# A change to a kernel

A Trainium2 kernel in Tile for eight cores. Each change is traced through the code before it is run; then its result is given, and at the end why.

## The inputs

From the reference program:

~~~python
D_MODEL = 2048
BATCH = 1
SEQ = 256
DEPTH = 1
GRID_W = 64
HEAD_DIM = 128
NA_HEADS = 4
NA_WIN_R = 8
NA_WIN_C = 16
DA_HEADS = 4
DA_QK_DIM = 64
DA_V_DIM = 2 * DA_QK_DIM
DA_BLOCK = 128
GDN_HEADS = 8
GDN_DK = 128
GDN_DV = 128
GDN_CONV = 5
GDN_CHUNK = 64
N_BRANCHES = 3
FFN_HIDDEN = (((8 * D_MODEL + 2) // 3 + 255) // 256) * 256
RMS_EPS = 1e-6
NA_W = NA_HEADS * HEAD_DIM
DA_QK_W = DA_HEADS * 2 * DA_QK_DIM
DA_V_W = DA_HEADS * DA_V_DIM
GDN_K_W = GDN_HEADS * GDN_DK
GDN_V_W = GDN_HEADS * GDN_DV
GDN_CONV_CH = 2 * GDN_K_W + GDN_V_W
IN_SIZES = (NA_W, NA_W, NA_W, DA_QK_W, DA_QK_W, DA_V_W, GDN_K_W, GDN_K_W, GDN_V_W, GDN_V_W, 2 * GDN_HEADS, 2 * GDN_HEADS)
IN_WIDTH = sum(IN_SIZES)
kernel_name = "hybrid_natten_diffattn_gdn_block"
~~~

The reference program's inputs, by name, type and shape, before any split over the cores:

~~~text
x: bfloat16 [1, 256, 2048]
c: bfloat16 [1, 2048]
ada_w: bfloat16 [1, 2048, 12288]
ada_b: bfloat16 [1, 12288]
norm1_g: bfloat16 [1, 2048]
norm2_g: bfloat16 [1, 2048]
w_in: bfloat16 [1, 2048, 7200]
gate_w: bfloat16 [1, 2048, 6144]
gate_b: bfloat16 [1, 6144]
na_qnorm_g: bfloat16 [1, 128]
na_knorm_g: bfloat16 [1, 128]
na_rpb: bfloat16 [1, 4, 15, 31]
da_qnorm_g: bfloat16 [1, 64]
da_knorm_g: bfloat16 [1, 64]
da_lambda: bfloat16 [1, 4, 64]
da_subln_g: bfloat16 [1, 128]
gdn_conv_w: bfloat16 [1, 5, 3072]
gdn_a_log: bfloat16 [1, 2, 8]
gdn_dt_bias: bfloat16 [1, 2, 8]
gdn_norm_g: bfloat16 [1, 128]
w_branch_a: bfloat16 [1, 512, 2048]
w_branch_b: bfloat16 [1, 512, 2048]
w_branch_c: bfloat16 [1, 1024, 2048]
w_out: bfloat16 [1, 2048, 2048]
ffn_w1: bfloat16 [1, 2048, 5632]
ffn_w3: bfloat16 [1, 2048, 5632]
ffn_w2: bfloat16 [1, 5632, 2048]
~~~

## The kernel

This version passes the check below. Parts that the changes do not touch are left out, as marked.

~~~python
import math
import numpy as np
import ml_dtypes
from concourse import bass, mybir
BF = mybir.dt.bfloat16
F32 = mybir.dt.float32
A = mybir.AluOpType
F = mybir.ActivationFunctionType
RG = [list(range(8))]
ALL = ("core_a", "core_b", "hbm")
EPS = 1e-6
def input_shard_spec():
    return {k: (None, None, ALL) for k in ("w_branch_a", "w_branch_b", "w_branch_c", "w_out", "ffn_w1", "ffn_w3", "ffn_w2")}
def _consts():
    bf = ml_dtypes.bfloat16
    p = np.arange(128)
    i = np.arange(256)
    ident = np.eye(128)
    up = (p[:, None] <= p[None]).astype(float)
    lf = []
    for l in range(6):
        b = 1 << l
        r, c = p[:, None], p[None]
        lf.append(((r // (2 * b) == c // (2 * b)) & ((r // b) % 2 == 1) & ((c // b) % 2 == 0)).astype(float))
    half = lambda m: np.concatenate([m[:64, :64], m[64:, 64:]], axis=0)
# ... lines 26 to 30 left out
    for r in range(8):
# ... lines 32 to 34 left out
        if na:
            typ[r, :, 2] = 128 ** -0.5
            typ[r, :, 4] = 1.0
            mty[r] = 1.0 / 128
        else:
            typ[r, :64, 2] = 0.125
            typ[r, 64:, 3] = 0.125
# ... lines 42 to 44 left out
        for t in range(2):
            q = t * 128 + p
            if na:
                qc, kc = q % 64, i % 64
                st = np.clip(qc - 8, 0, 48)
                ok = (kc[None] >= st[:, None]) & (kc[None] < st[:, None] + 16)
                amask[r, :, t] = np.where(ok, 0.0, -1e9)
            else:
                amask[r, :, t] = -(2.0 ** (-2.0 * (r - 3))) * np.abs(q[:, None] - i[None])
    return ident.astype(bf), cst, typ, mty.astype(bf), amask.reshape(8, 128, 512).astype(bf)
class Plan:
    def __init__(self, pe):
        self.pe = pe
        self.now = 0.0
        self.chains = []
        self.fill = []
        self.done = {}
    def matmul(self, out, lhsT, rhs, **kw):
        n = 1
        for d in rhs.shape[1:]:
            n *= d
        self.now += max(n / 1950.0, 0.03)
        if kw.get("tile_position"):
            self.now += 0.01
        return self.pe.matmul(out, lhsT, rhs, **kw)
    def transpose(self, out, in_, identity):
        self.now += 0.07
        return self.pe.transpose(out, in_, identity)
    def spawn(self, gen, prio, after=0.0):
        self.chains.append([prio, len(self.chains), self.now + after, gen])
        self.chains.sort(key=lambda c: c[:2])
    def fin(self, name, after=0.0):
        self.done[name] = self.now + after
    def until(self, *names):
        while any(n not in self.done for n in names):
            yield 0.05
        t = max(self.done[n] for n in names) - self.now
        if t > 0:
            yield t
    def run(self):
        while self.chains or self.fill:
            c = next((c for c in self.chains if c[2] <= self.now + 1e-6), None)
            if c is not None:
                try:
                    c[2] = next(c[3]) + self.now
                except StopIteration:
                    self.chains.remove(c)
                continue
            if self.fill and self.fill[0][0] <= self.now + 1e-6:
                try:
                    next(self.fill[0][1])
                except StopIteration:
                    self.fill.pop(0)
                continue
            self.now = min([c[2] for c in self.chains] + [f[0] for f in self.fill[:1]])
def kernel(tc, ins, outs):
    nc = tc.nc
    idn_n, cst_n, typ_n, mty_n, amask_n = _consts()
    cons = dict(idn=nc.inline_tensor(idn_n, name="c_idn"), cst=nc.inline_tensor(cst_n, name="c_cst"),
                typ=nc.inline_tensor(typ_n, name="c_typ"), mty=nc.inline_tensor(mty_n, name="c_mty"),
                amask=nc.inline_tensor(amask_n, name="c_amask"))
    pids = (nc.sync.partition_id(), nc.scalar.partition_id(), nc.gpsimd.partition_id(), nc.vector.partition_id())
    with tc.sbuf_pool(name="keep", bufs=1) as K, tc.sbuf_pool(name="wts", bufs=1) as W, \
            tc.psum_pool(name="ps", bufs=8) as P:
        g = {}
        def kt(name, shape, dt=BF):
            g[name] = K.tile(shape, dt, name=name)
            return g[name]
        hT = kt("hT", [128, 16, 256])
        kt("modS", [128, 4], F32)
        kt("modG", [128, 8, 4], F32)
        kt("w4s", [128, 2, 32])
        kt("w4", [128, 8, 2, 32])
        kt("yaS", [128, 256])
        kt("yaG", [128, 8, 256])
        kt("ycS", [128, 256])
        kt("ycG", [128, 8, 256])
        g["mgS"] = [K.tile([128, 256], BF, name=f"mgS{c}") for c in range(2)]
        g["mgG"] = [K.tile([128, 8, 256], BF, name=f"mgG{c}") for c in range(2)]
        g["x2G"] = [K.tile([128, 8, 257], BF, name=f"x2G{c}") for c in range(2)]
        kt("ssS", [1, 256], F32)
        kt("ssG", [8, 256], F32)
        hv = [hT[:, 8 * c:8 * c + 8, :] for c in range(2)]
        g["gG"] = [t[:] for t in g["mgG"]] + [g["yaG"][:], g["ycG"][:]] + hv
        g["fG"] = [t[:].rearrange("p r c -> p (r c)")[:, 0:2048].rearrange("p (r c) -> p r c", r=8) for t in g["x2G"]]
        shared = [t[:] for t in [g["modG"], g["w4"], g["yaG"], g["ycG"]] + g["mgG"] + g["x2G"] + [g["ssG"], hT]]
        with tc.collective(replica_groups=RG, shared_outs=shared, sems=18) as cc:
            sems = list(cc.sems)
            def gather(dst, src, pat="R p c -> S p R c", **kw):
                s = sems.pop(0)
                inc = cc.remote_dma_broadcast_einops(dst, src, remote_sem=s, repeat=pat, **kw)
                cc.wait_inc(s, inc, acquire=[dst])
            E_ = mybir.EngineType
            with tc.manual_schedule(engines={E_.PE, E_.Activation, E_.SP, E_.Pool}):
                late = _body(tc, ins, outs, nc, K, W, P, gather, pids, cons, g)
            with tc.manual_schedule(engines={E_.PE, E_.Activation, E_.SP, E_.Pool, E_.DVE}):
                late()
def _body(tc, ins, outs, nc, K, W, P, gather, pids, cons, g):
    V, S, G, T, SP = nc.vector, nc.scalar, nc.gpsimd, nc.tensor, nc.sync
    pid, pida, pidg, pidv = pids
    hT = g["hT"]
    kt_view = lambda ap: ap.rearrange("(k p) c -> p k c", p=128)
    ds = lambda r, mul, base, n: bass.ds(r * mul + base, n)
    X = mybir.AxisListType.X
    def ps(shape, dt=F32):
        return P.tile(shape, dt, name="ps", tag="ps")
    def w8(name):
        return W.tile([128, 4608], BF, name=name, tag="w8", bufs=6)
    def wtile():
        return W.tile([128, 2816], BF, name="win", tag="win", bufs=8)
    idn = K.tile([128, 128], BF, name="idn")
    ident = idn[:]
    tri = K.tile([128, 2, 384], BF, name="tri")
    cst = K.tile([128, 896], BF, name="cst")
    TF = [tri[:, 0, 128:384], tri[:, 0, 0:256]]
    TB = [tri[:, 1, 128:384], tri[:, 1, 0:256]]
    LM = [cst[:, l * 128:l * 128 + 128] for l in range(6)]
    flip = cst[:, 768:896]
    vc = K.tile([16, 128], BF, name="vc")
    va = K.tile([32, 128], BF, name="va")
    vb = K.tile([8, 128], BF, name="vb")
    v2 = K.tile([16, 256], BF, name="v2")
    typ = K.tile([128, 8], F32, name="typ")
    mty = K.tile([128, 128], BF, name="mty")
    amask = K.tile([128, 2, 256], BF, name="amask")
    rpbt = K.tile([128, 2, 4, 64], BF, name="rpbt")
    lamt = K.tile([128, 2, 2, 64], BF, name="lamt")
    alog = K.tile([128, 2], BF, name="alog")
    dtb = K.tile([128, 2], BF, name="dtb")
    xo = K.tile([128, 2, 256], BF, name="xo")
    epsT = K.tile([128, 1], F32, name="epsT")
    scr = K.tile([1, 4], F32, name="scr")
    V.memset(epsT[:], EPS)
    V.memset(tri[:], 0.0)
    V.memset(tri[:, 0, 256:384], 1.0)
    V.memset(tri[:, 1, 0:128], 1.0)
    for t_ in (va, vb, v2):
        V.memset(t_[:], 0.0)
    S.dma_start(out=ident, in_=cons["idn"][:, :])
    S.dma_start(out=vc[:], in_=ins["c"][0].rearrange("(a b) -> a b", a=16))
    S.dma_start(out=v2[0:6, :], in_=ins["ada_b"][0].rearrange("(s c) -> s c", s=6)[:, ds(pida, 256, 0, 256)])
    S.dma_start(out=va[0:16, :], in_=ins["norm1_g"][0].rearrange("(a b) -> a b", a=16))
    S.preload_act_table_set("natural_log_exp_and_others")
    win = ins["w_in"][0]
    w4s, w4 = g["w4s"], g["w4"]
    G.dma_start(out=w4s[:], in_=win[ds(pidg, 256, 0, 256), 7168:7200].rearrange("(k p) c -> p k c", p=128))
    for s_ in range(3):
        G.dma_start(out=va[16 + 5 * s_:21 + 5 * s_, :], in_=ins["gdn_conv_w"][0][:, ds(pidg, 128, 1024 * s_, 128)])
    G.dma_start(out=alog[:], in_=ins["gdn_a_log"][0][:, ds(pidg, 1, 0, 1)].rearrange("a b -> (a b)").partition_broadcast(128))
    G.dma_start(out=dtb[:], in_=ins["gdn_dt_bias"][0][:, ds(pidg, 1, 0, 1)].rearrange("a b -> (a b)").partition_broadcast(128))
    G.dma_start(out=v2[6:9, :], in_=ins["gate_b"][0].rearrange("(s c) -> s c", s=3)[:, ds(pidg, 256, 0, 256)])
    G.dma_start(out=v2[9:10, :], in_=ins["norm2_g"][0:1, ds(pidg, 256, 0, 256)])
    gather(w4[:], w4s[:], "R p k c -> S p R k c")
    def late_smalls():
        G.dma_start(out=typ[:], in_=cons["typ"][ds(pidg, 1, 0, 1), :, :].rearrange("a p c -> p (a c)"))
        G.dma_start(out=lamt[:], in_=ins["da_lambda"][0].rearrange("(a b) c -> a b c", a=2).partition_broadcast(128))
        G.dma_start(out=vb[0:1, :], in_=ins["gdn_norm_g"][0:1, :])
        G.dma_start(out=vb[1:2, :], in_=ins["na_qnorm_g"][0:1, :])
        G.dma_start(out=vb[2:3, :], in_=ins["na_knorm_g"][0:1, :])
        for h_ in range(2):
            G.dma_start(out=vb[3:4, 64 * h_:64 * h_ + 64], in_=ins["da_qnorm_g"][0:1, :])
            G.dma_start(out=vb[4:5, 64 * h_:64 * h_ + 64], in_=ins["da_knorm_g"][0:1, :])
        G.dma_start(out=vb[5:6, :], in_=ins["da_subln_g"][0:1, :])
        G.dma_start(out=mty[:], in_=cons["mty"][ds(pidg, 1, 0, 1), :, :].rearrange("a p c -> p (a c)"))
        G.dma_start(out=amask[:].rearrange("p a b -> p (a b)"), in_=cons["amask"][ds(pidg, 1, 0, 1), :, :].rearrange("a p c -> p (a c)"))
        for qr in range(4):
            src = bass.AP(ins["na_rpb"], (pidg % 4) * 465 + (7 - qr) * 31 - 48, [[1, 64], [31, 4], [1, 64]])
            G.dma_start(out=rpbt[64 * (qr % 2):64 * (qr % 2) + 64, qr // 2, :, :], in_=src)
    flight = []
    sync_dep = mybir.DependencyInfo(mybir.DependencyClass.Sync, mybir.DependencyReason.DATA)
    def ld(out, in_):
        i_ = SP.dma_start(out=out, in_=in_)
        if len(flight) >= 6:
            tc.add_manual_dep(i_.ins, flight[-6].ins.name, sync_dep, reason="bounds the loads in flight")
        flight.append(i_)
    ada = kt_view(ins["ada_w"][0])
    gk = kt_view(ins["gate_w"][0])
    wk = kt_view(win)
    P3 = ((0, 3), (3, 6), (6, 9), (9, 12), (12, 16))
    P2 = tuple((a, a + 2) for a in range(0, 16, 2))
    PM = ((0, 3), (3, 6), (6, 9), (9, 12), (12, 14), (14, 16))
    def load_cols(name, src, pieces=P3):
        t = w8(name)
        v = t[:, 0:4096].rearrange("p (k c) -> p k c", k=16)
        for a, b in pieces:
            ld(v[:, a:b, :], src(a, b))
        return v
    load_ada = lambda sec, pieces=P3: load_cols(f"ada{sec}", lambda a, b: ada[:, a:b, ds(pid, 256, 2048 * sec, 256)], pieces)
    load_gate = lambda br, pieces=P3: load_cols(f"gate{br}", lambda a, b: gk[:, a:b, ds(pid, 256, 2048 * br, 256)], pieces)
    def load_win(colf, pieces=P3):
        v = wtile()[:, 0:2048].rearrange("p (k c) -> p k c", k=16)
        for a, b in pieces:
            ld(v[:, a:b, :], wk[:, a:b, bass.ds(colf, 128)])
        return v
    xin = ins["x"][0].rearrange("(t p) c -> p t c", p=128)
    x = [wtile()[:, 0:2048] for _ in range(2)]
    for t_ in range(2):
        for a in range(0, 2048, 1024):
            ld(x[t_][:, a:a + 1024], xin[:, t_, a:a + 1024])
    ada_sh1 = load_ada(0)
    ada_sc1 = load_ada(1)
    acol = lambda off: pid * 128 + (pid // 4) * 1024 + off
    w_g = [load_gate(0, P2)]
    w_k = load_win(pid * 128 + 4096)
    def w2at(r_, j):
        s_, n = divmod(r_, 3)
        return w2t[s_][:, 5 * n + j, :] if j < 5 else w2t[2][:, 10 + r_, :]
    def sig3(dst, tmp):
        S.activation(tmp, tmp, F.Exp, scale=-1.0)
        S.activation(tmp, tmp, F.Ln, bias=1.0)
        S.activation(dst, tmp, F.Exp, scale=-1.0)
    cT = ps([128, 16], BF)
    T.transpose(cT[:], vc[:], ident[0:16, 0:16])
    cc_ = K.tile([128, 16], F32, name="cc_")
    V.tensor_scalar(cc_[:], cT[:], -40.0, None, A.max)
    csg = K.tile([128, 16], F32, name="csg")
    cx = K.tile([128, 16], F32, name="cx")
    V.tensor_copy(cx[:], cc_[:])
    sig3(csg[:], cx[:])
    csil = K.tile([128, 16], BF, name="csil")
    V.tensor_tensor(csil[:], csg[:], cc_[:], A.mult)
    ssx = K.tile([128, 4], F32, name="ssx")
    rsx = K.tile([128, 2], F32, name="rsx")
    junk = hT[:].rearrange("p (t k) c -> p t (k c)", t=2)
    S.activation(junk[:, 0, :], x[0], F.Square, accum_out=ssx[:, 0:1])
    V.scalar_tensor_tensor(junk[:, 1, 0:1024], x[1][:, 0:1024], 1.0, x[1][:, 0:1024], A.mult, A.mult, accum_out=ssx[:, 1:2])
    S.activation(rsx[:, 0:1], ssx[:, 0:1], F.Ln, bias=epsT[:], scale=1.0 / 2048)
    S.activation(rsx[:, 0:1], rsx[:, 0:1], F.Exp, scale=-0.5)
    S.activation(junk[:, 1, 1024:2048], x[1][:, 1024:2048], F.Square, accum_out=ssx[:, 2:3])
    V.tensor_tensor(ssx[:, 3:4], ssx[:, 1:2], ssx[:, 2:3], A.add)
    S.activation(rsx[:, 1:2], ssx[:, 3:4], F.Ln, bias=epsT[:], scale=1.0 / 2048)
    S.activation(rsx[:, 1:2], rsx[:, 1:2], F.Exp, scale=-0.5)
    dg = [K.tile([128, 128], BF, name=f"dg{t_}") for t_ in range(2)]
    for t_ in range(2):
        V.tensor_scalar(dg[t_][:], ident, rsx[:, t_:t_ + 1], None, A.mult)
    def xtrans(t_):
        for k4 in range(4):
            pt = ps([128, 4, 128])
            for j in range(4):
                T.matmul(pt[:, j, :], x[t_][:, (4 * k4 + j) * 128:(4 * k4 + j + 1) * 128], dg[t_][:], start=True, stop=True)
            (S.copy if k4 % 2 else V.tensor_copy)(hT[:, 4 * k4:4 * k4 + 4, 128 * t_:128 * t_ + 128], pt[:])
    for t_ in range(2):
        V.tensor_copy(xo[:, t_, :], x[t_][:, ds(pidv, 256, 0, 256)])
    xtrans(0)
    xtrans(1)
    v2T = ps([128, 2, 16], BF)
    for j in range(2):
        T.transpose(v2T[:, j, :], v2[:, 128 * j:128 * j + 128], ident[0:16, 0:16])
    vv2 = K.tile([128, 2, 16], F32, name="vv2")
    V.tensor_copy(vv2[:], v2T[:])
    vaT = ps([128, 32], BF)
    T.transpose(vaT[:], va[:], ident[0:32, 0:32])
    vva = K.tile([128, 32], F32, name="vva")
    V.tensor_copy(vva[:], vaT[:])
    def ada_cols(wts, out_ps, o0):
        for j in range(2):
            for k in range(16):
                T.matmul(out_ps[:, o0 + j:o0 + j + 1], wts[:, k, 128 * j:128 * j + 128], csil[:, k:k + 1], start=k == 0, stop=k == 15)
    modS, modG = g["modS"], g["modG"]
    for n, wt in enumerate((ada_sh1, ada_sc1)):
        mp = [ps([128, 1]) for _ in range(2)]
        for k in range(16):
            for j in range(2):
                T.matmul(mp[j][:], wt[:, k, 128 * j:128 * j + 128], csil[:, k:k + 1], start=k == 0, stop=k == 15)
        for j in range(2):
            V.tensor_tensor(modS[:, 2 * n + j:2 * n + j + 1], mp[j][:], vv2[:, j, n:n + 1], A.add)
    SP.dma_start(out=scr[:], in_=modS[0:1, :])
    warm = ps([128, 512])
    for _ in range(8):
        T.matmul(warm[:], ident, x[0][:, 0:512], start=True, stop=True)
    gather(modG[:], modS[:])
    w_q = load_win(pid * 128 + 3072)
    ld(tri[:, :, 128:256], cons["cst"][:, 0:256].rearrange("p (a c) -> p a c", a=2))
    w_aq = load_win(acol(0))
    ld(cst[:], cons["cst"][:, 256:1152])
    w_ak = load_win(acol(512))
    w_v = load_win(pid * 128 + 5120)
    w_av = load_win(acol(1024))
    w_z = load_win(pid * 128 + 6144)
    w_g.append(load_gate(1))
    w_g.append(load_gate(2))
    t = w8("wbr")
    w_br = t[:, 0:4096].rearrange("p (k c) -> p k c", k=16)
    for wi, n, o in (("w_branch_a", 4, 0), ("w_branch_b", 4, 4), ("w_branch_c", 8, 8)):
        for h_ in range(0, n, 2):
            ld(w_br[:, o + h_:o + h_ + 2, :], kt_view(ins[wi][0])[:, h_:h_ + 2, :])
    ada_gt1 = load_ada(2, PM)
    w_o = load_cols("wout", lambda a, b: kt_view(ins["w_out"][0])[:, a:b, :], PM)
    w1v, w3v = kt_view(ins["ffn_w1"][0]), kt_view(ins["ffn_w3"][0])
    w13 = {}
    w13t = {}
    def load_w13(ks, lo, hi):
        for k in ks:
            if k not in w13t:
                w13t[k] = wtile()[:].rearrange("p (a w c) -> p a w c", a=2, w=2)
            v = w13t[k]
            for w_, src in enumerate((w1v, w3v)):
                ld(v[:, :, w_, lo:hi], src[:, k:k + 3:2, lo:hi])
            for a in range(2):
                w13[k + 2 * a] = v[:, a]
# ... lines 345 to 347 left out
    scb = K.tile([1, 8], BF, name="scb")
    def loads_after(t_):
        SP.dma_start(out=scb[:], in_=t_[0:1, 0:8])
    def loads_mid():
        loads_after(g["mgS"][1])
        load_w13((8, 12, 1, 5), 0, 384)
    w2 = ins["ffn_w2"][0].rearrange("(r h) c -> r h c", r=8)
    w2t = []
    def loads_end(t_):
        loads_after(t_)
        load_w13((9, 13), 0, 384)
        load_w13((0, 4, 8, 12, 1, 5, 9, 13), 384, 704)
        for s_, rs in enumerate(((0, 1, 2), (3, 4, 5), (6, 7))):
            t = w8(f"w2_{s_}")
            v = t[:].rearrange("p (k c) -> p k c", c=256)
            for n, r_ in enumerate(rs):
                for a, b in ((0, 3), (3, 5)):
                    ld(v[:, 5 * n + a:5 * n + b, :], w2[r_, 128 * a:128 * b, :].rearrange("(j p) c -> p j c", p=128))
            if s_ == 2:
                for q_ in range(4):
                    ld(v[:, 10 + q_, :], w2[:, 640 + 16 * q_:656 + 16 * q_, :])
            w2t.append(v)
        return load_ada(5, PM)
    late_smalls()
    g1s = K.tile([128, 8, 2], F32, name="g1s")
    V.scalar_tensor_tensor(g1s[:], modG[:, :, 2:4], 1.0, vva[:, 0:16].rearrange("p (a b) -> p a b", b=2), A.add, A.mult)
    for k in range(16):
        sc_, sh_ = g1s[:, k // 2, k % 2:k % 2 + 1], modG[:, k // 2, k % 2:k % 2 + 1]
        if k % 3 == 2:
            S.activation(hT[:, k, :], hT[:, k, :], F.Identity, bias=sh_, scale=sc_)
        else:
            V.tensor_scalar(hT[:, k, :], hT[:, k, :], sc_, sh_, A.mult, A.add)
    with tc.sbuf_pool(name="early", bufs=1) as E:
        _mix(tc, nc, E, K, ps, hT, sig3, gather, g, locals())
    def late_part():
        with tc.sbuf_pool(name="late", bufs=1, reuse_waits="tile") as L:
            mix = L.tile([128, 16, 128], BF, name="mix")
            mgG, x2G, gG, fG = (g[n] for n in ("mgG", "x2G", "gG", "fG"))
            gS = [L.tile([128, 256], BF, name=f"gS{j}") for j in range(6)]
            fS = [L.tile([128, 256], BF, name=f"fS{t}") for t in range(2)]
            x2S = [L.tile([128, 257], BF, name=f"x2S{c}") for c in range(2)]
            mp2 = ps([128, 8])
            mod2 = K.tile([128, 4, 2], F32, name="mod2")
            pxo = ps([128, 2, 256])
            for ct in range(2):
                for t_ in range(2):
                    T.matmul(pxo[:, ct, 128 * t_:128 * t_ + 128], xo[:, t_, 128 * ct:128 * ct + 128], ident, start=True, stop=True)
            xrT = L.tile([128, 2, 256], F32, name="xrT")
            S.copy(xrT[:], pxo[:])
            for n, (sec, wt) in enumerate(((2, ada_gt1), (4, ada_sc2), (3, ada_sh2))):
                ada_cols(wt, mp2, 2 * n)
                V.tensor_tensor(mod2[:, n, :], mp2[:, 2 * n:2 * n + 2], vv2[:, :, sec], A.add)
            s2g = K.tile([128, 2], F32, name="s2g")
            V.scalar_tensor_tensor(s2g[:], mod2[:, 1, :], 1.0, vv2[:, :, 9], A.add, A.mult)
            gs = K.tile([128, 2], F32, name="gs")
            V.tensor_tensor(gs[:], s2g[:], mod2[:, 0, :], A.mult)
            xrs = L.tile([128, 2, 256], F32, name="xrs")
            for ct in range(2):
                S.activation(xrs[:, ct, :], xrT[:, ct, :], F.Copy, scale=s2g[:, ct:ct + 1])
            for ct in range(2):
                V.tensor_copy(x2S[ct][:, 256:257], mod2[:, 2, ct:ct + 1])
            onc = L.tile([128, 1], BF, name="onc")
            V.memset(onc[:], 1.0)
            on8 = L.tile([8, 128], F32, name="on8")
            V.memset(on8[:], 1.0 / 2048)
            x2 = L.tile([128, 2, 256], F32, name="x2")
            pss = ps([1, 256])
            pwo = [ps([128, 256]) for _ in range(2)]
            def wo(ct, kp):
                for r_ in range(8):
                    T.matmul(pwo[ct][:], w_o[:, 2 * r_ + kp, 128 * ct:128 * ct + 128], mgG[kp][:, r_, :], start=kp == 0 and r_ == 0, stop=kp == 1 and r_ == 7)
            wo(0, 0)
            sqs = []
            for ct in range(2):
                if ct:
                    wo(ct, 0)
                wo(ct, 1)
                V.scalar_tensor_tensor(x2S[ct][:, 0:256], pwo[ct][:], gs[:, ct:ct + 1], xrs[:, ct, :], A.mult, A.add)
                V.scalar_tensor_tensor(x2[:, ct, :], pwo[ct][:], mod2[:, 0, ct:ct + 1], xrT[:, ct, :], A.mult, A.add)
                gather(x2G[ct][:], x2S[ct][:])
                sq = L.tile([128, 256], BF, name=f"xsq{ct}")
                S.activation(sq[:], x2[:, ct, :], F.Square)
                sqs.append(sq)
            ada_gt2 = loads_end(x2S[1])
            onf = L.tile([128, 128], F32, name="onf")
            V.memset(onf[:], 0.5)
            idf = L.tile([128, 128], F32, name="idf")
            V.tensor_copy(idf[:], ident)
            x2n = L.tile([128, 2, 256], F32, name="x2n")
            px = ps([128, 2, 256])
            for t_ in range(2):
                for ct in range(2):
                    T.transpose(px[:, t_, 128 * ct:128 * ct + 128], x2[:, ct, 128 * t_:128 * t_ + 128], idf[:])
            S.copy(x2n[:], px[:])
            for ct in range(2):
                T.matmul(pss[:], onc[:], sqs[ct][:], start=ct == 0, stop=ct == 1)
            ssS, ssG = g["ssS"], g["ssG"]
            V.tensor_copy(ssS[:], pss[:])
            gather(ssG[:], ssS[:], "R p c -> S (R p) c")
            pu = {}
            rb = L.tile([128, 256], F32, name="rb")
            def rb_calc():
                prb = ps([128, 256])
                T.matmul(prb[:], on8[:], ssG[:], start=True, stop=True)
                S.activation(rb[:], prb[:], F.Ln, bias=epsT[:])
                S.activation(rb[:], rb[:], F.Exp, scale=-0.5)
                S.preload_act_table_set("exp_and_others")
            def up(u, par):
                if u not in pu:
                    pu[u] = ps([128, 257])
                for r_ in range(8):
                    k = 2 * r_ + par
                    w = w13[k][:, u % 2, 128 * (u // 2):128 * (u // 2) + 128] if u < 10 else mix[:, k, :]
                    T.matmul(pu[u][:], w, x2G[par][:, r_, :], start=par == 0 and r_ == 0, stop=par == 1 and r_ == 7)
            def glu(j):
                n = 128 if j < 5 else 64
                bh = L.tile([128, 2], F32, name="bh", bufs=2)
                b2 = L.tile([128, 1], F32, name="b2", bufs=2)
                t1 = L.tile([128, 256], F32, name="t1", bufs=2)
                t3 = L.tile([128, 256], F32, name="t3", bufs=2)
# ... lines 468 to 471 left out
                else:
                    p1 = pu[10][:]
                    p3s = L.tile([64, 257], F32, name="p3s")
                    S.copy(p3s[:], p1[64:128, :])
                    p3 = p3s[:]
                    V.tensor_tensor(t1[0:64], p1[0:64, 0:256], rb[0:64], A.mult)
                    V.tensor_copy(bh[0:64, 0:1], p1[0:64, 256:257])
                V.tensor_scalar(bh[0:n, 1:2], bh[0:n, 0:1], 0.5, None, A.mult)
                th = L.tile([128, 256], F32, name="fth", bufs=2)
                S.activation(th[0:n], t1[0:n], F.Tanh, bias=bh[0:n, 1:2], scale=0.5)
                u1 = L.tile([128, 256], F32, name="fu", bufs=2)
                S.activation(u1[0:n], t1[0:n], F.Identity, bias=bh[0:n, 0:1])
                V.tensor_tensor(t3[0:n], p3[0:n, 0:256], rb[0:n], A.mult)
                V.tensor_copy(b2[0:n], p3[0:n, 256:257])
                V.scalar_tensor_tensor(u1[0:n], th[0:n], 1.0, u1[0:n], A.add, A.mult)
                V.scalar_tensor_tensor(gS[j][0:n], t3[0:n], b2[0:n], u1[0:n], A.add, A.mult)
                if j < 5:
                    gather(gG[j], gS[j][:])
                else:
                    gather(gG[j][:, 0:4, :], gS[j][0:64], "R (q p) c -> S (R p) q c", sizes={"q": 4})
            gt2b = L.tile([128, 256], F32, name="gt2b")
            dgt = [L.tile([128, 128], F32, name=f"dgt{ct}") for ct in range(2)]
            def last_gate():
                mpg = ps([128, 2])
                ada_cols(ada_gt2, mpg, 0)
                V.tensor_tensor(mod2[:, 3, :], mpg[:], vv2[:, :, 5], A.add)
                for ct in range(2):
                    V.tensor_scalar(dgt[ct][:], idf[:], mod2[:, 3, ct:ct + 1], None, A.mult)
            def last_gate_rows():
                pgt = ps([128, 256])
                for ct in range(2):
                    T.matmul(pgt[:, 128 * ct:128 * ct + 128], onf[:], dgt[ct][:], start=True, stop=True)
                S.copy(gt2b[:], pgt[:])
# ... lines 505 to 525 left out
            def down(t_, lo, hi, js):
                if (t_, lo) not in pds:
                    pds[t_, lo] = ps([128, 256])
                pd = pds[t_, lo]
                steps = [(j, r_) for rs in ((0, 1, 2), (3, 4, 5), (6, 7)) for j in js if j < 4 for r_ in rs]
                steps += [(j, r_) for j in js if j >= 4 for r_ in range(8 if j < 5 else 4)]
                for j, r_ in steps:
                    T.matmul(pd[:, lo:hi], gG[j][:, r_, 128 * t_:128 * t_ + 128], w2at(r_, j)[:, lo:hi], start=j == 0 and r_ == 0, stop=j == 5 and r_ == 3)
            def close(t_, lo, hi):
                fm = L.tile([128, 256], F32, name="fm", bufs=2)
                V.tensor_tensor(fm[:, lo:hi], pds[t_, lo][:, lo:hi], gt2b[:, lo:hi], A.mult)
                V.tensor_tensor(fS[t_][:, lo:hi], fm[:, lo:hi], x2n[:, t_, lo:hi], A.add)
                gather(fG[t_][:, :, lo:hi], fS[t_][:, lo:hi])
                if t_ == 0:
                    SP.dma_start(out=outv[0][0:64], in_=fG[0][0:64].rearrange("p r c -> p (r c)"))
# ... lines 541 to 554 left out
def _mix(tc, nc, E, K, ps, hT, sig3, gather, g, env):
    V, S, G, T = nc.vector, nc.scalar, nc.gpsimd, nc.tensor
    w4, typ, mty, amask, rpbt, lamt, alog, dtb, epsT, vva, vv2, vb = (
        env[k] for k in "w4 typ mty amask rpbt lamt alog dtb epsT vva vv2 vb".split())
    TF, TB, LM, flip, ident, pidv, X = (env[k] for k in "TF TB LM flip ident pidv X".split())
    w_k, w_q, w_v, w_aq, w_ak, w_av, w_z, w_g, w_br = (
        env[k] for k in "w_k w_q w_v w_aq w_ak w_av w_z w_g w_br".split())
    FL = Plan(T)
    def et(name, shape=(128, 256), dt=BF, bufs=1):
        return E.tile(list(shape), dt, name=name, tag=name, bufs=bufs)
    def projT(wt, pt):
        for k in range(16):
            T.matmul(pt, wt[:, k, :], hT[:, k, :], start=k == 0, stop=k == 15)
            yield
    ones = et("ones", (128, 128))
    V.memset(ones[:], 1.0)
    raw = [et(f"raw{s_}", (128, 260)) for s_ in range(3)]
    cd = [et(f"cd{s_}", (128, 5, 128)) for s_ in range(3)]
    for s_ in (1, 0, 2):
        V.memset(raw[s_][:], 0.0)
        for i_ in range(5):
            V.tensor_scalar(cd[s_][:, i_, :], ident, vva[:, 16 + 5 * s_ + i_:17 + 5 * s_ + i_], None, A.mult)
    ngb = vv2[:, :, 6:9]
    gth = {}
    def gate(b, ct):
        pg = ps([128, 256])
        for k in range(16):
            T.matmul(pg[:], w_g[b][:, k, 128 * ct:128 * ct + 128], hT[:, k, :], start=k == 0, stop=k == 15)
            yield
        xg = et("xg", dt=F32, bufs=2)
        V.tensor_scalar(xg[:], pg[:], ngb[:, ct, b:b + 1], -40.0, A.add, A.max)
        t_ = et(f"gth{b}{ct}")
        sig3(t_[:], xg[:])
        gth[b, ct] = t_
    lgp = [ps([128, 32]) for _ in range(2)]
    g00 = gate(0, 0)
    for k in range(16):
        for c in range(2):
            T.matmul(lgp[c][:], hT[:, k, 128 * c:128 * c + 128], w4[:, k // 2, k % 2, :], start=k == 0, stop=k == 15)
        next(g00)
    pk = ps([128, 256])
    lg = et("lg", (128, 2, 4), F32)
    for c in range(2):
        V.tensor_copy(lg[:, c, :], lgp[c][:].rearrange("p (g h) -> p g h", h=8)[:, :, bass.ds(pidv, 1)].rearrange("p g h -> p (g h)"))
    lnb = et("lnb", (128, 2, 2), F32)
    bx = et("bx", (128, 2, 2), F32)
    V.tensor_scalar(bx[:], lg[:, :, 0:2], -40.0, None, A.max)
    av = et("av_", (128, 2, 2), F32)
    V.tensor_tensor(av[:], lg[:, :, 2:4], dtb[:].unsqueeze(1).broadcast_to([128, 2, 2]), A.add)
    aab = et("aab", (128, 2, 2), F32)
    S.activation(aab[:], av[:], F.Abs)
    S.activation(aab[:], aab[:], F.Exp, scale=-1.0)
    nA = et("nA", (128, 2), F32)
    S.activation(nA[:], alog[:], F.Exp)
    S.activation(aab[:], aab[:], F.Ln, bias=1.0)
    S.activation(bx[:], bx[:], F.Exp, scale=-1.0)
    S.activation(bx[:], bx[:], F.Ln, bias=1.0)
    V.tensor_scalar(lnb[:], bx[:], -1.0, None, A.mult)
    sp_ = et("sp_", (128, 2, 2), F32)
    V.scalar_tensor_tensor(sp_[:], av[:], 0.0, aab[:], A.max, A.add)
    gg = et("gg", (128, 2, 2), F32)
    V.scalar_tensor_tensor(gg[:], sp_[:], -1.0, nA[:].unsqueeze(1).broadcast_to([128, 2, 2]), A.mult, A.mult)
    ghl = et("ghl", (128, 2, 2, 2))
    V.tensor_copy(ghl[:, :, :, 0], gg[:])
    V.tensor_tensor(ghl[:, :, :, 1], gg[:], ghl[:, :, :, 0], A.subtract)
    gB = et("gB", (128, 8, 128))
    V.tensor_copy(gB[:], ghl[:].rearrange("p c d h -> p (c d h)").unsqueeze(2).broadcast_to([128, 8, 128]))
    vbT = ps([128, 8], BF)
    T.transpose(vbT[:], vb[:], ident[0:8, 0:8])
    vvb = et("vvb", (128, 8), F32)
    g["vvb"] = vvb
    V.tensor_copy(vvb[:], vbT[:])
    gains = et("gains", (128, 4), F32)
    gt_ = et("gt_", (128, 2), F32)
    V.tensor_scalar(gt_[:], vvb[:, 3:5], typ[:, 1:2], None, A.mult)
    V.scalar_tensor_tensor(gt_[:], vvb[:, 1:3], typ[:, 0:1], gt_[:], A.mult, A.add)
    V.tensor_scalar(gains[:, 0:2], typ[:, 2:4], gt_[:, 0:1], None, A.mult)
    V.tensor_copy(gains[:, 2:3], gt_[:, 1:2])
    V.scalar_tensor_tensor(gains[:, 3:4], vvb[:, 5:6], typ[:, 1:2], typ[:, 0:1], A.mult, A.add)
    le = et("le", (128, 2), F32)
    lpr = et("lpr", (128, 2, 64), F32)
    V.tensor_tensor(lpr[:], lamt[:, :, 0, :], lamt[:, :, 1, :], A.mult)
    V.tensor_reduce(le[:], lpr[:], X, A.add)
    S.activation(le[:], le[:], F.Exp)
    cf = et("cf", (128, 2), F32)
    V.memset(cf[:], 1.0)
    V.tensor_tensor(cf[:, 1:2], le[:, 1:2], le[:, 0:1], A.subtract)
    V.scalar_tensor_tensor(cf[:, 1:2], cf[:, 1:2], -0.2, typ[:, 1:2], A.add, A.mult)
    next(g00, None)
    for _ in gate(0, 1):
        pass
    for _ in projT(w_k, pk[:]):
        pass
    V.tensor_copy(raw[1][:, 2:258], pk[:])
    T = FL
    def sigsteps(dst, xc, mul=None):
        S.activation(xc, xc, F.Exp, scale=-1.0)
        yield 0.45
        S.activation(xc, xc, F.Ln, bias=1.0)
        yield 0.45
        S.activation(dst, xc, F.Exp, scale=-1.0)
    def silu(dst, src, shape=(128, 256)):
        xc = et("xc", dt=F32, bufs=2)
        xs = et("xs", dt=F32, bufs=2)
        V.tensor_scalar(xc[:], src, -40.0, None, A.max)
        yield 0.6
        S.activation(xs[:], xc[:], F.Exp, scale=-1.0)
        yield 0.45
        S.activation(xs[:], xs[:], F.Ln, bias=1.0)
        yield 0.45
        S.activation(xs[:], xs[:], F.Exp, scale=-1.0)
        yield 0.45
        V.tensor_tensor(dst, xs[:], xc[:], A.mult)
    def qproj():
        pq = ps([128, 256])
        yield from projT(w_q, pq[:])
        S.copy(raw[0][:, 2:258], pq[:])
        FL.spawn(qkpath(0, "q"), 3, 0.7)
    vn = et("vn", (128, 2, 128))
    def vproj():
        pv = ps([128, 256])
        yield from projT(w_v, pv[:])
        S.copy(raw[2][:, 2:258], pv[:])
        FL.spawn(vconv(), 3, 0.7)
    def vconv():
        pcv = ps([128, 2, 128])
        for c in range(2):
            for i_ in range(5):
                T.matmul(pcv[:, c, :], raw[2][:, i_ + 128 * c:i_ + 128 * c + 128], cd[2][:, i_, :], start=i_ == 0, stop=i_ == 4)
        yield 0.2
        yield from silu(vn[:].rearrange("p a b -> p (a b)"), pcv[:].rearrange("p a b -> p (a b)"))
        FL.fin("vn", 0.6)
    apj = {}
    def aproj(nm, w):
        p_ = ps([128, 256])
        yield from projT(w, p_[:])
        apj[nm] = et(f"ap{nm}", dt=F32)
        S.copy(apj[nm][:], p_[:])
        apj[nm + "sq"] = et(f"asq{nm}")
        S.activation(apj[nm + "sq"][:], p_[:], F.Square)
        FL.fin("a" + nm, 0.9)
    avn = et("avn", (128, 2, 128))
    def avproj():
        pav = ps([128, 2, 128])
        for c in range(2):
            for k in range(16):
                T.matmul(pav[:, c, :], hT[:, k, 128 * c:128 * c + 128], w_av[:, k, :], start=k == 0, stop=k == 15)
                if k % 2:
                    yield
        S.copy(avn[:], pav[:])
        FL.fin("av", 0.6)
    z2 = et("z2")
    def zproj():
        pz = ps([128, 256])
        yield from projT(w_z, pz[:])
        def post():
            yield from silu(z2[:], pz[:])
            FL.fin("z", 0.6)
        FL.spawn(post(), 6, 0.2)
    def gate_late(b, ct):
        pg = ps([128, 256])
        for k in range(16):
            T.matmul(pg[:], w_g[b][:, k, 128 * ct:128 * ct + 128], hT[:, k, :], start=k == 0, stop=k == 15)
            yield
        def post():
            xg = et("xg", dt=F32, bufs=2)
            V.tensor_scalar(xg[:], pg[:], ngb[:, ct, b:b + 1], -40.0, A.add, A.max)
            yield 0.6
            t_ = et(f"gth{b}{ct}")
            yield from sigsteps(t_[:], xg[:])
            gth[b, ct] = t_
            FL.fin(f"g{b}{ct}", 0.5)
        FL.spawn(post(), 7, 0.2)
    bias = et("abias", (128, 2, 256))
    def attn_bias():
        pbi = ps([128, 512])
        T.matmul(pbi[:], flip, rpbt[:].rearrange("p a b c -> p (a b c)"), start=True, stop=True)
        yield 0.2
        V.scalar_tensor_tensor(bias[:].rearrange("p a b -> p (a b)"), pbi[:], typ[:, 0:1], amask[:].rearrange("p a b -> p (a b)"), A.mult, A.add)
        FL.fin("bias", 1.0)
    def attn():
        qm, akT = [], et("akT")
        for nm in ("q", "k"):
            yield from FL.until("a" + nm)
            spn = ps([128, 256])
            T.matmul(spn[:], mty[:], apj[nm + "sq"][:], start=True, stop=True)
            yield 0.2
            arn = et(f"rn2{nm}", dt=F32)
            S.activation(arn[:], spn[:], F.Ln, bias=epsT[:])
            yield 0.5
            S.activation(arn[:], arn[:], F.Exp, scale=-0.5)
            yield 0.5
            if nm == "k":
                V.scalar_tensor_tensor(akT[:], apj["k"][:], gains[:, 2:3], arn[:], A.mult, A.mult)
            else:
                for m in range(2):
                    o_ = et(f"aqT{m}")
                    V.scalar_tensor_tensor(o_[:], apj["q"][:], gains[:, m:m + 1], arn[:], A.mult, A.mult)
                    qm.append(o_)
        yield 0.6
        yield from FL.until("bias")
        pss, nmx, pr, sm, am = [], [], [], [], []
        def soft(t_):
            yield 0.2
            nmx = et(f"nmx{t_}", (128, 2), F32)
            V.tensor_reduce(nmx[:], pss[t_][:], X, A.max, negate=True)
            yield 0.9
            pr = et(f"pr{t_}", (128, 2, 256))
            sm = et(f"sm{t_}", (128, 2), F32)
            for m in range(2):
                S.activation(pr[:, m, :], pss[t_][:, m, :], F.Exp, bias=nmx[:, m:m + 1], accum_out=sm[:, m:m + 1])
                yield 0.5
            rc = et(f"rc{t_}", (128, 2), F32)
# ... lines 768 to 774 left out
        for t_ in range(2):
# ... lines 776 to 784 left out
        for t_ in range(2):
# ... lines 786 to 861 left out
    AT, PT, UF = {}, {}, []
    blk = (slice(0, 64), slice(64, 128))
    def gdn():
# ... lines 865 to 882 left out
        TU = [idc, idc]
        for l in range(6):
# ... lines 885 to 908 left out
            TU = [nt[:, :, d] for d in range(2)]
# ... lines 910 to 931 left out
        Z = {}
# ... lines 933 to 1005 left out
    yaG, ycG = g["yaG"], g["ycG"]
    def prod(b, ct):
        pb = ps([128, 256])
        ks = ((0, 4), (4, 8), (8, 16))[b]
        for k in range(*ks):
            src = yaG[:, k, :] if k < 8 else ycG[:, k - 8, :]
            T.matmul(pb[:], w_br[:, k, 128 * ct:128 * ct + 128], src, start=k == ks[0], stop=k == ks[1] - 1)
        return pb
# ... lines 1014 to 1030 left out
~~~

## The check

Each version is built for the chip and then run in the instruction-level simulator with its race detector on. The run must end, and the outputs must be finite and agree with the reference within bounds. A version can fail by a data race, a semaphore race, a deadlock, NaN or inf, wrong values, a read of memory that it has not written, or a refusal by the build. The simulator fills memory that was never written with NaN and refuses most reads of bytes that still belong to an earlier tile. Tile gives a tile its slot at its first write; tiles of one tag take their slots in the order in which the code first writes them, while other ready work may be reordered; a deadlock over slots is found when the kernel is built.

## Change 1, to the kernel above

~~~diff
--- before.py
+++ after.py
@@ -111,6 +111,7 @@
             g[name] = K.tile(shape, dt, name=name)
             return g[name]
         hT = kt("hT", [128, 16, 256])
+        kt("hL", [128, 16, 32])
         kt("modS", [128, 4], F32)
         kt("modG", [128, 8, 4], F32)
         kt("w4s", [128, 2, 32])
@@ -128,7 +129,7 @@
         g["gG"] = [t[:] for t in g["mgG"]] + [g["yaG"][:], g["ycG"][:]] + hv
         g["fG"] = [t[:].rearrange("p r c -> p (r c)")[:, 0:2048].rearrange("p (r c) -> p r c", r=8) for t in g["x2G"]]
         shared = [t[:] for t in [g["modG"], g["w4"], g["yaG"], g["ycG"]] + g["mgG"] + g["x2G"] + [g["ssG"], hT]]
-        with tc.collective(replica_groups=RG, shared_outs=shared, sems=18) as cc:
+        with tc.collective(replica_groups=RG, shared_outs=shared, sems=20) as cc:
             sems = list(cc.sems)
             def gather(dst, src, pat="R p c -> S p R c", **kw):
                 s = sems.pop(0)
@@ -237,10 +238,9 @@
             ld(v[:, a:b, :], wk[:, a:b, bass.ds(colf, 128)])
         return v
     xin = ins["x"][0].rearrange("(t p) c -> p t c", p=128)
-    x = [wtile()[:, 0:2048] for _ in range(2)]
-    for t_ in range(2):
-        for a in range(0, 2048, 1024):
-            ld(x[t_][:, a:a + 1024], xin[:, t_, a:a + 1024])
+    x = wtile()[0:32, 0:2048]
+    for a in range(0, 2048, 1024):
+        ld(x[:, a:a + 1024], ins["x"][0][ds(pid, 32, 0, 32), a:a + 1024])
     ada_sh1 = load_ada(0)
     ada_sc1 = load_ada(1)
     acol = lambda off: pid * 128 + (pid // 4) * 1024 + off
@@ -263,30 +263,22 @@
     sig3(csg[:], cx[:])
     csil = K.tile([128, 16], BF, name="csil")
     V.tensor_tensor(csil[:], csg[:], cc_[:], A.mult)
-    ssx = K.tile([128, 4], F32, name="ssx")
-    rsx = K.tile([128, 2], F32, name="rsx")
-    junk = hT[:].rearrange("p (t k) c -> p t (k c)", t=2)
-    S.activation(junk[:, 0, :], x[0], F.Square, accum_out=ssx[:, 0:1])
-    V.scalar_tensor_tensor(junk[:, 1, 0:1024], x[1][:, 0:1024], 1.0, x[1][:, 0:1024], A.mult, A.mult, accum_out=ssx[:, 1:2])
-    S.activation(rsx[:, 0:1], ssx[:, 0:1], F.Ln, bias=epsT[:], scale=1.0 / 2048)
-    S.activation(rsx[:, 0:1], rsx[:, 0:1], F.Exp, scale=-0.5)
-    S.activation(junk[:, 1, 1024:2048], x[1][:, 1024:2048], F.Square, accum_out=ssx[:, 2:3])
-    V.tensor_tensor(ssx[:, 3:4], ssx[:, 1:2], ssx[:, 2:3], A.add)
-    S.activation(rsx[:, 1:2], ssx[:, 3:4], F.Ln, bias=epsT[:], scale=1.0 / 2048)
-    S.activation(rsx[:, 1:2], rsx[:, 1:2], F.Exp, scale=-0.5)
-    dg = [K.tile([128, 128], BF, name=f"dg{t_}") for t_ in range(2)]
-    for t_ in range(2):
-        V.tensor_scalar(dg[t_][:], ident, rsx[:, t_:t_ + 1], None, A.mult)
-    def xtrans(t_):
-        for k4 in range(4):
-            pt = ps([128, 4, 128])
-            for j in range(4):
-                T.matmul(pt[:, j, :], x[t_][:, (4 * k4 + j) * 128:(4 * k4 + j + 1) * 128], dg[t_][:], start=True, stop=True)
-            (S.copy if k4 % 2 else V.tensor_copy)(hT[:, 4 * k4:4 * k4 + 4, 128 * t_:128 * t_ + 128], pt[:])
-    for t_ in range(2):
-        V.tensor_copy(xo[:, t_, :], x[t_][:, ds(pidv, 256, 0, 256)])
-    xtrans(0)
-    xtrans(1)
+    ssx = K.tile([32, 4], F32, name="ssx")
+    junk = wtile()[0:32, 0:2048]
+    S.activation(junk[:, 0:1024], x[:, 0:1024], F.Square, accum_out=ssx[:, 0:1])
+    V.scalar_tensor_tensor(junk[:, 1024:2048], x[:, 1024:2048], 1.0, x[:, 1024:2048], A.mult, A.mult, accum_out=ssx[:, 1:2])
+    V.tensor_tensor(ssx[:, 2:3], ssx[:, 0:1], ssx[:, 1:2], A.add)
+    S.activation(ssx[:, 3:4], ssx[:, 2:3], F.Ln, bias=epsT[0:32], scale=1.0 / 2048)
+    S.activation(ssx[:, 3:4], ssx[:, 3:4], F.Exp, scale=-0.5)
+    dg = K.tile([32, 32], BF, name="dg")
+    V.tensor_scalar(dg[:], ident[0:32, 0:32], ssx[:, 3:4], None, A.mult)
+    ptx = ps([128, 16, 32])
+    for k in range(16):
+        T.matmul(ptx[:, k, :], x[:, 128 * k:128 * k + 128], dg[:], start=True, stop=True)
+    xG = [g[n][:].rearrange("p r (k c) -> p r k c", k=8) for n in ("yaG", "ycG")]
+    for c in range(2):
+        (S.copy if c else V.tensor_copy)(g["hL"][:, 8 * c:8 * c + 8, :], ptx[:, 8 * c:8 * c + 8, :])
+        gather(xG[c], g["hL"][:, 8 * c:8 * c + 8, :], "R p k c -> S p R k c")
     v2T = ps([128, 2, 16], BF)
     for j in range(2):
         T.transpose(v2T[:, j, :], v2[:, 128 * j:128 * j + 128], ident[0:16, 0:16])
@@ -311,7 +303,7 @@
     SP.dma_start(out=scr[:], in_=modS[0:1, :])
     warm = ps([128, 512])
     for _ in range(8):
-        T.matmul(warm[:], ident, x[0][:, 0:512], start=True, stop=True)
+        T.matmul(warm[:], ident, ada_sh1[:, 0:2, :], start=True, stop=True)
     gather(modG[:], modS[:])
     w_q = load_win(pid * 128 + 3072)
     ld(tri[:, :, 128:256], cons["cst"][:, 0:256].rearrange("p (a c) -> p a c", a=2))
@@ -323,6 +315,7 @@
     w_z = load_win(pid * 128 + 6144)
     w_g.append(load_gate(1))
     w_g.append(load_gate(2))
+    ld(xo[:], xin[:, :, ds(pid, 256, 0, 256)])
     t = w8("wbr")
     w_br = t[:, 0:4096].rearrange("p (k c) -> p k c", k=16)
     for wi, n, o in (("w_branch_a", 4, 0), ("w_branch_b", 4, 4), ("w_branch_c", 8, 8)):
@@ -373,10 +366,11 @@
     V.scalar_tensor_tensor(g1s[:], modG[:, :, 2:4], 1.0, vva[:, 0:16].rearrange("p (a b) -> p a b", b=2), A.add, A.mult)
     for k in range(16):
         sc_, sh_ = g1s[:, k // 2, k % 2:k % 2 + 1], modG[:, k // 2, k % 2:k % 2 + 1]
+        src, dst = xG[k // 8][:, :, k % 8, :], hT[:, k, :].rearrange("p (r c) -> p r c", r=8)
         if k % 3 == 2:
-            S.activation(hT[:, k, :], hT[:, k, :], F.Identity, bias=sh_, scale=sc_)
+            S.activation(dst, src, F.Identity, bias=sh_, scale=sc_)
         else:
-            V.tensor_scalar(hT[:, k, :], hT[:, k, :], sc_, sh_, A.mult, A.add)
+            V.tensor_scalar(dst, src, sc_, sh_, A.mult, A.add)
     with tc.sbuf_pool(name="early", bufs=1) as E:
         _mix(tc, nc, E, K, ps, hT, sig3, gather, g, locals())
     def late_part():
@@ -619,6 +613,12 @@
     V.tensor_tensor(ghl[:, :, :, 1], gg[:], ghl[:, :, :, 0], A.subtract)
     gB = et("gB", (128, 8, 128))
     V.tensor_copy(gB[:], ghl[:].rearrange("p c d h -> p (c d h)").unsqueeze(2).broadcast_to([128, 8, 128]))
+    next(g00, None)
+    for _ in gate(0, 1):
+        pass
+    for _ in projT(w_k, pk[:]):
+        pass
+    V.tensor_copy(raw[1][:, 2:258], pk[:])
     vbT = ps([128, 8], BF)
     T.transpose(vbT[:], vb[:], ident[0:8, 0:8])
     vvb = et("vvb", (128, 8), F32)
@@ -640,12 +640,6 @@
     V.memset(cf[:], 1.0)
     V.tensor_tensor(cf[:, 1:2], le[:, 1:2], le[:, 0:1], A.subtract)
     V.scalar_tensor_tensor(cf[:, 1:2], cf[:, 1:2], -0.2, typ[:, 1:2], A.add, A.mult)
-    next(g00, None)
-    for _ in gate(0, 1):
-        pass
-    for _ in projT(w_k, pk[:]):
-        pass
-    V.tensor_copy(raw[1][:, 2:258], pk[:])
     T = FL
     def sigsteps(dst, xc, mul=None):
         S.activation(xc, xc, F.Exp, scale=-1.0)
~~~

### Trace

1. The hunks, in order.
 - `hL` [128,16,32] BF is added to the pool `keep`.
 - `sems` goes from 18 to 20.
 - `x` becomes one `win` tile holding this core's 32 rows, instead of two tiles holding all 256.
 - The norm works on 32 partitions; `junk` becomes a `win` tile; `ptx` is one PSUM tile. Two new gathers go into `yaG` and `ycG`, viewed as `xG`.
 - The warm-up matmul reads `ada_sh1[:, 0:2, :]`.
 - `xo` is loaded by DMA, not copied from `x`.
 - The modulation reads `xG` and writes `hT`.
 - In `_mix`, the rest of gate (0,0), gate (0,1) and `projT(w_k)` move above `vbT`.

2. Does the semaphore count fit? The printed gathers of the old version are w4, modG, ya and yc (left-out lines), two mg, two x2, ss, six g, and f. Without f that is 15, leaving 3 for the f gathers, whose calls are left out. Two more gathers with 20 semaphores keep the balance. Each call pops its own semaphore, so no two gathers share a count.

3. Are the row norms right? `ds(pid, 32, 0, 32)` gives rows 0..31 for core 0 and 224..255 for core 7. Columns 0:1024 go to ScalarE and 1024:2048 to VectorE, then the sums are added in `ssx[:, 2:3]`. Ln with scale 1/2048 and Exp with -0.5 give the reciprocal root. `epsT[0:32]` is written by the early memset. `dg` is [32,32]. No unwritten byte is read.

4. Is `ptx` legal? 16×32 fp32 is 2048 bytes, one bank. Each matmul has K=32, M=128, N=32 and `start=True`. The Trainium skill's PSUM page says that a first matmul clears written-bits over the bank, not data; nothing accumulates here, so the 16 blocks survive. VectorE copies blocks 0..7 and ScalarE blocks 8..15 of one bank; Tile's bank tracking serializes two engines on one bank. Both copies have distinct halves of `hL`.

5. Do the gather shapes agree? The source is [128,8,32], pattern "R p k c -> S p R k c", the destination [128,8,8,32] from a 256-wide row split as 8×32. In the read, `xG[k // 8][:, :, k % 8, :]` is [128, 8, 32], and column r*32+c of `hT` is row 32r+c of x. For k=0, 8 and 15 the picks are (0,0), (1,0), (1,7), which match `hL` block k. `hT` is written whole before any projection.

6. Do the `win` slots still turn over? Order of first writes: x, w_k, junk, w_q, w_aq, w_ak, w_v, w_av, then w_z as the ninth. The old order also had nine, with x0 and x1 at the front. w_z takes the slot of junk, whose two writers finish before x's last readers, the `ptx` matmuls, which need only loads queued earlier. The next tile, the first of `w13`, needs x or w_k released; the w_k projection needs modG, w_k and the gathers, all issued earlier on SP or independent of it. No cycle appears.

7. The warm-up: `ada_sh1[:, 0:2, :]` is 128 × 512 values, loaded before the ada matmuls. The output is [128,512] and the operand [128,2,256]; the element counts agree, and the plan's own `for d in rhs.shape[1:]` foresees operands of several dims. Whether the builder compares shapes exactly is not printed. The tile's `w8` slot is reused by a later `w8` tile, for which the tracked reader is waited on.

8. `xo` is [128,2,256] and `xin[:, :, ds(pid, 256, 0, 256)]` matches; its first read is `pxo` in the late part. The moved `_mix` lines use `pk`, `raw`, `gate`, all defined above. `vbT` needs `vb`, unchanged. PSUM live tiles there: two lgp, gate pg, pk, second pg, under 8. That closes.

9. Does the double use of `yaG`/`ycG` stay ordered across cores? Core A's ya broadcast writes the `yaG` of every peer B. B reads those bytes as `xG[0]` for k=0..7 in the modulation. For safety A's send must follow B's reads by a chain of waits.
 What A has waited for before its ya send: w4, the two x gathers, modG. All B's sends in those precede B's reads: B sends `modS` before it receives all of `modG`, and only then computes `g1s` and reads `xG`. Between the modulation and the ya gather, the printed code has no further exchange: projections, gate and attention are local.
 So B may sit before its modulation, for example with a late ACT or DVE queue, while A, already holding everything, sends ya.

10. Do the old reuses lean on the same gap? `gG[2]` reuses `yaG` after mg, x2 and ss gathers; B sends mgS only after `prod` read `yaG`, and A waits for mg. `hT` as `gG[4]` follows B's projections through the same mg gather. `fG` over `x2G` follows B's g sends, which need B's `up` reads. Each old reuse has a data chain from the reader to the writer. The new one has none. The same holds for `ycG`: the yc send need not follow anything that a peer sent after its modulation.

11. Could a hidden handshake close it? `acquire=[dst]` on `wait_inc` orders the receiver's later reads after arrival. Tile's own dependency tracking orders A's own reads of `yaG` before A's later use of it, not B's. Collectives do have ready signals that peers wait for, and `shared_outs` names these tiles; whether one is raised per broadcast, after B's last read, or once on entry is not visible. The printed lines show no such signal between the two writes of `yaG`.

12. Weighing. Norm, shapes, slots and semaphores close. The open fault is B's reading of `xG` against a peer's ya or yc broadcast into the same bytes, with no printed chain of waits; timing alone separates them by the projections and attention. A race detector that follows waits rather than time would report it. The residual doubt is a per-broadcast ready signal. The forecast is a data race on `yaG`/`ycG`.

Verdict before the run: it fails with a data race (chance of passing: 42 in 100).

### Result

The version failed with a data race.

~~~text
concourse.bass_interp.WorkerRaceCondition: Worker process crashed during simulation: 1 (exit code 1), 2 (exit code 1), 3 (exit code 1), 4 (exit code 1), 5 (exit code 1), 6 (exit code 1), 7 (exit code 1), 8 (exit code 1)
Worker 1 raised bass_rust.RaceCondition: Multi-core race on yaG_118: prior op issued by core 0, current op issued by core 4 (detected on core 0)
WRITE(yaG_118) without proper synchronization with prior op READ(yaG_118) which is core 0 DVE instruction #46, but this WRITE is only synchronized with core 0 DVE instructions through #30.
Prior Instruction I-453 : DVE TensorScalarPtr wait:S[DVE_88]>=45 out=[dt.bfloat16@hT_111_set:[[4096, 128], [1, 256]]] in=[dt.bfloat16@yaG_118_set:[[2048, 128], [256, 8], [1, 32]], dt.float32@g1s_451_set:[[16, 128], [1, 1]], dt.float32@modG_114_set:[[32, 128], [1, 1]]] op0=AluOpType.mult reverse0=False op1=AluOpType.add reverse1=False apply_transpose=False is_tensor_scalar_addr=False is_scalar_tensor_tensor=False is_tensor_tensor_scan=False negate_second_output=False  update:S[DVE_88]++1 layer=timed_kernel
Current Instruction I-1186 :  PL RemoteDMABroadcastHostgenTriggerAnt wait:S[DVE_88]>=144 out=[dt.bfloat16@yaG_118_set:[[2048, 128], [1, 2048]]] in=[dt.bfloat16@yaS_117_set:[[256, 128], [1, 256]]] contiguous_bytes=512 remote_sem=105 remote_sem_name=collective_4_88 local_sem_update=SyncUpdate(sync_type='semaphore', id=141, ant_name='DMAHOSTGEN1_88', update_mode='sem-add-imm', update_value=16, update_reg=None) src_stride_d=0 src_stride_i=262144 src_stride_j=0 dst_stride_s=512 dst_stride_i=262144 dst_stride_j=0 dim_i=128 dim_j=1 dst_shared=False cce=0 cce_dtype=0 replica_group_size=8 port_peer_onl [cut]
Prior Instruction Traceback:
File "kernel.py", line 140, in kernel
late = _body(tc, ins, outs, nc, K, W, P, gather, pids, cons, g)
File "kernel.py", line 373, in _body
V.tensor_scalar(dst, src, sc_, sh_, A.mult, A.add)
~~~

## Trying a fix

Step 9 found this fault: core 4's I-1186 broadcasts `yaS` into core 0's `yaG`, ordered behind core 0's DVE only through #30, while I-453, #46, reads `xG[0]`. `ycG` has the same slip. `mgG` is rewritten only after every peer's ya has arrived.

~~~diff
--- before.py
+++ after.py
@@ -276,5 +276,5 @@
     for k in range(16):
         T.matmul(ptx[:, k, :], x[:, 128 * k:128 * k + 128], dg[:], start=True, stop=True)
-    xG = [g[n][:].rearrange("p r (k c) -> p r k c", k=8) for n in ("yaG", "ycG")]
+    xG = [m_[:].rearrange("p r (k c) -> p r k c", k=8) for m_ in g["mgG"]]
     for c in range(2):
         (S.copy if c else V.tensor_copy)(g["hL"][:, 8 * c:8 * c + 8, :], ptx[:, 8 * c:8 * c + 8, :])
~~~

A peer's ya send needs projections over all 16 blocks of `hT`, hence its reads of both `xG` tiles. `prod` waits for ya before `mgS` exists, so the mg broadcast follows those reads. Shapes, space and semaphore count stay the same. The mg sends and their sources are left out, so this order is likely, not certain. A fault after the ya send may still have been hidden. Chance of passing: 85 in 100.

The patched version passed the check.

The pass confirms that with `xG` in `mgG` the check finds no fault in either tile; the patched version was not run on a chip. The patch cures the fault and gives up no part of the change. The cause states the order of `mgG` as certain, but the lines that fill `yaS` and `mgS` and send mg are left out, as the forecast concedes. Two shared tiles of their own would also remove the reuse, at a cost in space; whether they fit was not tried.

## Why change 1 failed

By default `cc.wait_inc` executes nothing itself and makes this core's later accesses to the acquired buffers wait. A sender therefore learns that a peer has finished reading only through something that the peer sent after the read. Before the change `yaG` and `ycG` had no reader ahead of their own gathers, so in the printed lines nothing had to be ordered before those sends.

On a chip core 4 must first run its projections and attention while core 0 has one short modulation left, so timing likely keeps the two apart, but no wait does.

The trace in hindsight. Step 9 decided it, by listing what A has waited for before its ya send and finding nothing from B after the modulation.

Step 2 is false in "The printed gathers of the old version are": the mg gather calls are not printed, and neither are those of ya and yc, which the step itself marks as left out. It is also loose in "the f gathers, whose calls are left out", since `close` prints that gather and only the invocations of `close` are missing.

Step 6 is incomplete in "which need only loads queued earlier": the `ptx` matmuls also need `dg[:]`, made by ScalarE and VectorE work. That work in turn needs only `x`, `ident` and `epsT`, so the conclusion that no cycle appears stands.

Steps 2, 9 and 10 rest partly on left-out lines. The result settles step 11's doubt: no ready signal orders this pair. Step 10's remark on `ycG` was never tested alone, since the patched version moves both views.

To carry over. When a buffer that peers write by broadcast is given an earlier use, check that each sender's later broadcast waits, directly or through a chain of other cores, for something that every peer sent after finishing the earlier read.
